# A change to a kernel

A Trainium2 kernel in Tile for eight cores. Each change is traced through the code before it is run; then its result is given, and at the end why.

## The inputs

From the reference program:

~~~python
D_MODEL = 1024
BATCH = 1
SEQ = 256
DEPTH = 2
N_META = 16
BLOCK_Q = 128
HEAD_DIM = 128
FOX_HEADS = 4
SB_HEADS = 4
FOX_WIDTH = FOX_HEADS * HEAD_DIM
SB_WIDTH = SB_HEADS * HEAD_DIM
LRU_WIDTH = 512
LRU_BLOCKS = 8
LRU_BLOCK_DIM = LRU_WIDTH // LRU_BLOCKS
LRU_C = 8.0
CONV_WIDTH = 4
N_BRANCH = 3
D_FF = 2816
N_EXPERTS = 8
TOP_K = 2
D_FF_EXPERT = 3584
N_DENSE = (DEPTH + 1) // 2
N_MOE = DEPTH // 2
RMS_EPS = 1e-6
NEG = -1e30
SPLIT_SIZES = (3 * FOX_WIDTH, FOX_HEADS, 3 * SB_WIDTH, LRU_WIDTH, LRU_WIDTH, N_BRANCH * D_MODEL)
IN_COLS = 3 * FOX_WIDTH + FOX_HEADS + 3 * SB_WIDTH + 2 * LRU_WIDTH + N_BRANCH * D_MODEL
kernel_name = 'hybrid_fox_stickbreak_rglru_moe'
_drawn_inputs = setup_float32
def setup_float32(seed: int = 0) -> dict:
    key = jax.random.key(0)
    ks = iter(jax.random.split(key, 40))
    f32 = jnp.float32
    def nrm(shape, scale):
        return jax.random.normal(next(ks), shape, f32) * scale
    u = jax.random.uniform(next(ks), (DEPTH, LRU_WIDTH), f32, 0.9, 0.999)
    a_base = u ** (1.0 / LRU_C)
    lru_lambda = jnp.log(a_base) - jnp.log1p(-a_base)
    return {
        'x': nrm((BATCH, SEQ, D_MODEL), 1.0),
        'meta_tokens': nrm((N_META, D_MODEL), 1.0),
        'g_mix': 1.0 + nrm((DEPTH, D_MODEL), 0.02),
        'w_in': nrm((DEPTH, D_MODEL, IN_COLS), D_MODEL ** -0.5),
        'b_forget': 3.0 + nrm((DEPTH, FOX_HEADS), 0.5),
        'b_gate': nrm((DEPTH, N_BRANCH * D_MODEL), 0.02),
        'conv_w': nrm((DEPTH, CONV_WIDTH, LRU_WIDTH), CONV_WIDTH ** -0.5),
        'conv_b': nrm((DEPTH, LRU_WIDTH), 0.02),
        'lru_wa': nrm((DEPTH, LRU_BLOCKS, LRU_BLOCK_DIM, LRU_BLOCK_DIM), LRU_BLOCK_DIM ** -0.5),
        'lru_ba': nrm((DEPTH, LRU_WIDTH), 0.02),
        'lru_wx': nrm((DEPTH, LRU_BLOCKS, LRU_BLOCK_DIM, LRU_BLOCK_DIM), LRU_BLOCK_DIM ** -0.5),
        'lru_bx': nrm((DEPTH, LRU_WIDTH), 0.02),
        'lru_lambda': lru_lambda,
        'w_fox_o': nrm((DEPTH, FOX_WIDTH, D_MODEL), FOX_WIDTH ** -0.5),
        'w_sb_o': nrm((DEPTH, SB_WIDTH, D_MODEL), SB_WIDTH ** -0.5),
        'w_lru_o': nrm((DEPTH, LRU_WIDTH, D_MODEL), LRU_WIDTH ** -0.5),
        'w_out': nrm((DEPTH, D_MODEL, D_MODEL), D_MODEL ** -0.5),
        'g_ffn': 1.0 + nrm((DEPTH, D_MODEL), 0.02),
        'ffn_w_gate': nrm((N_DENSE, D_MODEL, D_FF), D_MODEL ** -0.5),
        'ffn_w_up': nrm((N_DENSE, D_MODEL, D_FF), D_MODEL ** -0.5),
        'ffn_w_down': nrm((N_DENSE, D_FF, D_MODEL), D_FF ** -0.5),
        'router_w': nrm((N_MOE, D_MODEL, N_EXPERTS), D_MODEL ** -0.5),
        'moe_w_gate': nrm((N_MOE, N_EXPERTS, D_MODEL, D_FF_EXPERT), D_MODEL ** -0.5),
        'moe_w_up': nrm((N_MOE, N_EXPERTS, D_MODEL, D_FF_EXPERT), D_MODEL ** -0.5),
        'moe_w_down': nrm((N_MOE, N_EXPERTS, D_FF_EXPERT, D_MODEL), D_FF_EXPERT ** -0.5),
        'g_final': 1.0 + nrm((D_MODEL,), 0.02),
    }
def setup_float32(seed=0):
    import zlib
    import numpy as np
    out = dict(_drawn_inputs(seed))
    spreads = {}
    factors = {'b_gate': 2.87, 'lru_ba': 12.923, 'lru_bx': 7.556, 'g_final': 7.935}
    for name, (base, spread) in spreads.items():
        noise = np.random.default_rng([zlib.crc32(name.encode()), seed]).standard_normal(out[name].shape)
        drawn = base * np.exp(spread * noise) if base else spread * noise
        out[name] = __import__('jax').numpy.asarray(drawn.astype(out[name].dtype))
    for name, factor in factors.items():
        out[name] = (out[name] * factor).astype(out[name].dtype)
    return out
def setup_inputs():
    return {k: jnp.asarray(v).astype(jnp.bfloat16) for k, v in setup_float32(0).items()}
~~~

## The kernel

This version passes the check below. Parts that the changes do not touch are left out, as marked.

~~~python
import numpy as np
import concourse.bass as bass
from concourse import mybir
from contextlib import ExitStack
BF = mybir.dt.bfloat16
HF = mybir.dt.float16
F32 = mybir.dt.float32
U32 = mybir.dt.uint32
I32 = mybir.dt.int32
A = mybir.AluOpType
AF = mybir.ActivationFunctionType
AX = mybir.AxisListType
ALL = ("core_a", "core_b", "hbm")
L = 272
NEG = -1e30
EPS = 1e-6
CAP = 96
SCALE = 128 ** -0.5
GELU_C = 0.7978845608028654
LNEXP_SET = 6
SILU_SET = 18
CH = ((0, 128), (1, 128), (2, 16))
def input_shard_spec():
    return {
        "x": (None, None, ALL),
# ... lines 26 to 46 left out
def kernel(tc, ins, outs):
    nc = tc.nc
    V, S, T, P, D = nc.vector, nc.scalar, nc.tensor, nc.gpsimd, nc.sync
    mm = T.matmul
    E = mybir.EngineType
    pid = nc.partition_id()
# ... lines 53 to 65 left out
    bk_t = nc.inline_tensor((same / 1024).astype(np.float32), name="bk_tab")
    def load_table(i):
        S.add_instruction(mybir.InstLoadActFuncSet(
            name=nc.get_next_instruction_name(), engine=E.Activation, ins=[], outs=[], act_func_set_id=i))
    es = ExitStack()
    with es:
        es.enter_context(nc.allow_non_contiguous_dma(reason="small parameter loads"))
        wp = es.enter_context(tc.tile_pool(name="wp", bufs=1))
        cp = es.enter_context(tc.tile_pool(name="cp", bufs=1))
        bp = es.enter_context(tc.tile_pool(name="bp", bufs=1))
        ps = es.enter_context(tc.tile_pool(name="ps", bufs=1, space=bass.MemoryType.PSUM))
        es.enter_context(tc.manual_schedule(engines={E.PE, E.Activation, E.DVE, E.Pool, E.SP}))
        def psa(shape=(128, 512), dt=F32):
            return ps.tile(list(shape), dt, name="psa", tag="a", bufs=4)
        def psb(shape=(128, 512), dt=F32):
            return ps.tile(list(shape), dt, name="psb", tag="b", bufs=2)
        def psc(shape=(128, 512), dt=F32):
            return ps.tile(list(shape), dt, name="psc", tag="c", bufs=2)
        def warm(us):
            t = psb()
            for _ in range(round(us / 0.213)):
                mm(t[:, 0:256], onesb[:], onesb[:].unsqueeze(1).to_broadcast([128, 2, 128]), start=True, stop=True)
        def wslot(tag):
            return wp.tile([128, 12288], BF, name="w" + tag, tag=tag)
        stream = []
        def push(cost, fn):
            stream.append((cost, fn))
        def release(us, after=None):
            first = True
            while stream and us > 0:
                cost, fn = stream.pop(0)
                us -= cost
                d = fn()
                if first and after is not None:
                    tc.add_manual_dep(
                        d.ins, after.ins.name,
                        mybir.DependencyInfo(mybir.DependencyClass.Sync, mybir.DependencyReason.DATA),
                        reason="weight stream pacing")
                first = False
        HG = bp.tile([128, 8, L], HF, name="HG")
        RW = bp.tile([8, 384], HF, name="RW")
        OB = bp.tile([128, 8, L], HF, name="OB")
        LB = bp.tile([64, 8, L], HF, name="LB")
        MB = bp.tile([128, 8, L], HF, name="MB")
        HT = HG[:, :, 0:256].rearrange("p r (t f) -> p r t f", t=2)
        ST = bp.tile([128, 8, 18], F32, name="STB")
        slotD = wp.tile([128, 12288], BF, name="wD", tag="D")
        ACTB = slotD[:, 0:3 * 8 * L].bitcast(HF).rearrange("p (j r t) -> p j r t", j=3, r=8)
        xt = cp.tile([128, 3, 128], BF, name="xt")
        x = ins["x"]
        D.dma_start(out=xt[16:128, 0, :], in_=x[0, 0:112, :])
        S.dma_start(out=xt[0:16, 0, :], in_=ins["meta_tokens"][:, :])
        D.dma_start(out=xt[:, 1, :], in_=x[0, 112:240, :])
        S.dma_start(out=xt[0:16, 2, :], in_=x[0, 240:256, :])
        pc = cp.tile([128, 8], F32, name="pc")
        gm = cp.tile([128, 2], BF, name="gm")
        gf = cp.tile([128, 2], BF, name="gf")
        S.dma_start(out=gm[:], in_=ins["g_mix"].rearrange("l p -> p l"))
        cwb = cp.tile([64, 2, 4], BF, name="cwb")
        pb = cp.tile([128, 3, 2], BF, name="pb")
        wab = cp.tile([64, 2, 2, 64], BF, name="wab")
        bgb = cp.tile([128, 2, 3], BF, name="bgb")
        bfb = cp.tile([1, 2], BF, name="bfb")
        isF, isS, pidc, rowc, negS, mF, mS = (pc[:, i:i + 1] for i in range(7))
        def load_mix(l, tag):
            w = wslot(tag)
            wi = ins["w_in"]
            def part(cost, off, n, dst, c0=0):
                push(cost, lambda: D.dma_start(
                    out=dst[:, :, c0:c0 + n],
                    in_=wi[l, :, bass.ds(off, n)].rearrange("(k p) c -> p k c", p=128)))
# ... lines 137 to 146 left out
            r["f"] = w[:, 10240:10248].rearrange("p (k c) -> p k c", k=8)
            part(0.45, pid % 4 + 1536, 1, r["f"])
            part(0.73, pid * 64 + 3076, 64, r["l"])
            part(0.73, pid * 64 + 3588, 64, r["l"], 64)
            part(1.46, hbase, 128, r["q"])
            part(1.46, hbase + 512, 128, r["k"])
            part(1.46, hbase + 1024, 128, r["v"])
            for b in range(3):
                part(1.46, pid * 128 + (4100 + 1024 * b), 128, r["g"][b])
            push(0.73, lambda: D.dma_start(out=r["lo"], in_=ins["w_lru_o"][l].rearrange("(k p) c -> p k c", p=64)))
            push(0.73, lambda: D.dma_start(out=r["fo"], in_=ins["w_fox_o"][l].rearrange("(k p) c -> p k c", p=128)))
            push(0.73, lambda: D.dma_start(out=r["so"], in_=ins["w_sb_o"][l].rearrange("(k p) c -> p k c", p=128)))
            push(1.46, lambda: D.dma_start(out=r["wo"], in_=ins["w_out"][l].rearrange("(k p) c -> p k c", p=128)))
            return r
        def load_moe(j, tag):
            w = wslot(tag)
            r = (
# ... lines 164 to 167 left out
            for i, n in ((0, "moe_w_gate"), (1, "moe_w_up")):
                for h in range(2):
                    push(1.58, lambda i=i, n=n, h=h: D.dma_start(
                        out=r[i][:, 4 * h:4 * h + 4, :],
                        in_=ins[n][0, 0, 512 * h:512 * h + 512, 512 * j:512 * j + 512].rearrange("(k p) c -> p k c", p=128)))
            for h in range(2):
                push(1.58, lambda h=h: D.dma_start(
                    out=r[2][:, 2 * h:2 * h + 2, :],
                    in_=ins["moe_w_down"][0, 0, 512 * j + 256 * h:512 * j + 256 * h + 256, :].rearrange("(a p) c -> p a c", p=128)))
            return r
        W = {0: load_mix(0, "A")}
# ... lines 179 to 181 left out
        fd = wB[:, 5632:8704].rearrange("p (r j c) -> p r j c", r=8, j=3)
        push(2.2, lambda: D.dma_start(out=fg, in_=ins["ffn_w_gate"][0].rearrange("(k p) c -> p k c", p=128)))
        push(2.2, lambda: D.dma_start(out=fu, in_=ins["ffn_w_up"][0].rearrange("(k p) c -> p k c", p=128)))
        fdsrc = ins["ffn_w_down"][0].rearrange("(r q) c -> r q c", r=8)
        for j, n in CH[0:2] + ((2, 96),):
            push(1.3, lambda j=j, n=n: D.dma_start(
                out=fd[0:n, :, j, :], in_=fdsrc[:, 128 * j:128 * j + n, :].rearrange("r p c -> p r c")))
        W[1] = load_mix(1, "C")
        G = [load_moe(0, "g0"), load_moe(1, "g1")]
        release(1.9)
        for i, n in enumerate(("lru_wa", "lru_wx")):
            D.dma_start(out=wab[:, :, i, :], in_=ins[n].rearrange("l o i j -> i (l o) j"))
        D.dma_start(out=pb[0:64, 2, :], in_=ins["lru_lambda"].rearrange("l c -> c l"))
        S.dma_start(out=pc[:], in_=percore_t[bass.ds(pid, 1), :, :].rearrange("o p c -> p (o c)"))
        S.dma_start(out=bfb[:], in_=ins["b_forget"][:, bass.ds(pid % 4, 1)].rearrange("l o -> o l"))
        S.dma_start(out=cwb[:], in_=ins["conv_w"].rearrange("l j c -> c l j"))
        def small_loads():
            for a, n, i in ((0, "conv_b", 0), (64, "conv_b", 0), (0, "lru_ba", 1), (64, "lru_bx", 1)):
                D.dma_start(out=pb[a:a + 64, i, :], in_=ins[n].rearrange("l c -> c l"))
        def late_loads():
            for l in range(2):
                D.dma_start(out=bgb[:, l, :], in_=ins["b_gate"][l].rearrange("(b c p) -> p b c", b=3, p=128)[:, :, bass.ds(pid, 1)].rearrange("p b c -> p (b c)"))
            D.dma_start(out=gf[:], in_=ins["g_ffn"][:, bass.ds(pid * 128, 128)].rearrange("l p -> p l"))
        onesb = cp.tile([128, 128], BF, name="onesb")
        P.memset(onesb[:], 1.0)
        identb = cp.tile([128, 128], BF, name="identb")
        P.affine_select(out=identb[:], in_=onesb[:], pattern=[[-1, 128]], compare_op=A.is_equal, fill=0.0, base=0, channel_multiplier=1)
        onesf = cp.tile([128, 128], F32, name="onesf")
        P.memset(onesf[:], 1.0)
        onecol = onesf[:, 0:1]
        epsc = cp.tile([128, 1], F32, name="epsc")
        P.memset(epsc[:], EPS)
        rnb = cp.tile([8, 128], BF, name="rnb")
        P.memset(rnb[:], 1.0)
        P.memset(RW[:], 0.0)
        zerob = cp.tile([128, 128], BF, name="zerob")
        P.memset(zerob[:], 0.0)
        gmf = cp.tile([128, 2], F32, name="gmf")
        V.tensor_copy(out=gmf[:], in_=gm[:])
        hT = bp.tile([128, L], F32, name="hT")
        hps = psa([128, L], BF)
        T.transpose(hps[:, 0:128], xt[:, 0, :], identb[:])
        T.transpose(hps[:, 128:256], xt[:, 1, :], identb[:])
        T.transpose(hps[:, 256:272], xt[0:16, 2, :], identb[0:16, 0:16])
        V.tensor_copy(out=hT[:], in_=hps[:])
        NS = 24
        cc = es.enter_context(tc.collective(
            replica_groups=[list(range(8))],
            shared_outs=[HG[:], RW[:], OB[:], LB[:], MB[:], ST[:], slotD[:]], sems=NS))
        semi = [0]
        def bcast(out, in_, **kw):
            s = cc.sems[semi[0]]
            semi[0] += 1
            inc = cc.remote_dma_broadcast_einops(out, in_, remote_sem=s, **kw)
            cc.wait_inc(s, inc, acquire=[out])
        mpctx = tc.tile_pool(name="mp", bufs=1)
        mp = mpctx.__enter__()
        def rsqrt(out, in_, scale=1.0):
            S.activation(out=out, in_=in_, func=AF.Ln, bias=epsc[0:out.shape[0]], scale=scale)
            return S.activation(out=out, in_=out, func=AF.Exp, scale=-0.5)
        def sigmoid_tail(t):
            S.activation(out=t, in_=t, func=AF.Ln, bias=onecol[0:t.shape[0]])
            S.activation(out=t, in_=t, func=AF.Exp, scale=-1.0)
        def norm_send(g):
            hg = mp.tile([128, L], HF, name="hg")
            ih = V.tensor_scalar(out=hg[:], in0=hT[:], scalar1=g, scalar2=None, op0=A.mult)
            sq = mp.tile([128, L], BF, name="sq")
            S.activation(out=sq[:], in_=hT[:], func=AF.Square)
            bcast(HG[:], hg[:], repeat="R p f -> S p R f")
            rp = psc([1, L])
            mm(rp[:], onesb[:, 0:1], sq[:], start=True, stop=True)
            row = mp.tile([1, L], HF, name="row")
            i = V.tensor_scalar(out=row[:], in0=rp[:], scalar1=1.0 / 1024, scalar2=None, op0=A.mult)
            bcast(RW[:, 0:L], row[:], repeat="R p f -> S (R p) f")
            warm(2.6)
            return ih, i
        def proj(wt, kk=8, src=HG):
            t = psa([wt.shape[2], L])
            for k in range(kk):
                mm(t[:], wt[:, k, :], src[:, k, :], start=(k == 0), stop=(k == kk - 1))
            return t
        def rbc_start():
            rp = psc([128, L])
            mm(rp[:], rnb[:], RW[:, 0:L], start=True, stop=True)
            rbc = mp.tile([128, L], F32, name="rbc")
            rsqrt(rbc[:], rp[:])
            return rbc
        def consts2():
            c = {}
            c["identf"] = cp.tile([128, 128], F32, name="identf")
            c["maskT"] = cp.tile([128, 128], BF, name="maskT")
            P.affine_select(out=c["maskT"][:], in_=zerob[:], pattern=[[1, 128]], compare_op=A.is_ge, fill=NEG, base=0, channel_multiplier=-1)
            V.scalar_tensor_tensor(out=c["maskT"][:], in0=identb[:], scalar=negS, in1=c["maskT"][:], op0=A.mult, op1=A.add)
            c["id2"] = cp.tile([64, 2, 64], BF, name="id2")
            for i in range(2):
                P.tensor_copy(out=c["id2"][:, i, :], in_=identb[0:64, 0:64])
            cw = cp.tile([64, 2, 4], F32, name="cw")
            V.tensor_copy(out=cw[:], in_=cwb[:])
            c["cw"] = cw
            c["dg"] = cp.tile([64, 2, 4, 128], BF, name="dg")
            for j in range(4):
                V.tensor_scalar(out=c["dg"][:, 0, j, :], in0=c["id2"][:].rearrange("p a b -> p (a b)"), scalar1=cw[:, 0, j:j + 1], scalar2=None, op0=A.mult)
            c["maskS"] = cp.tile([128, 128], BF, name="maskS")
            P.affine_select(out=c["maskS"][:], in_=zerob[:], pattern=[[-1, 128]], compare_op=A.is_ge, fill=NEG, base=0, channel_multiplier=1)
            triS = cp.tile([128, 128], BF, name="triS")
            P.affine_select(out=triS[:], in_=onesb[:], pattern=[[-1, 128]], compare_op=A.is_ge, fill=0.0, base=0, channel_multiplier=1)
            c["triS"] = cp.tile([128, 128], BF, name="triSm")
            P.tensor_scalar(out=c["triS"][:], in0=triS[:], scalar1=mS, scalar2=None, op0=A.mult)
            c["oneS"] = cp.tile([128, 128], BF, name="oneSm")
            P.tensor_scalar(out=c["oneS"][:], in0=onesb[:], scalar1=mS, scalar2=None, op0=A.mult)
            pf = cp.tile([128, 3, 2], F32, name="pf")
            V.tensor_copy(out=pf[:, 0:2, :], in_=pb[:, 0:2, :])
            V.tensor_copy(out=pf[0:64, 2, :], in_=pb[0:64, 2, :])
            c["cb"] = pf[:, 0, :]
            nba = cp.tile([128, 2], F32, name="nba")
            V.tensor_scalar(out=nba[:], in0=pf[:, 1, :], scalar1=-1.0, scalar2=None, op0=A.mult)
            c["nba"] = nba
            bfn = cp.tile([1, 2], F32, name="bfn")
            V.tensor_scalar(out=bfn[:], in0=bfb[:], scalar1=-1.0, scalar2=None, op0=A.mult)
            c["bfn"] = bfn
            c1 = cp.tile([64, 2, 2], F32, name="c1")
            y0 = cp.tile([64, 2], F32, name="y0")
            y1 = cp.tile([64, 2], F32, name="y1")
            V.tensor_scalar(out=y0[:], in0=pf[0:64, 2, :], scalar1=-1.0, scalar2=None, op0=A.mult)
            V.tensor_scalar(out=y1[:], in0=y0[:], scalar1=40.0, scalar2=None, op0=A.min)
            S.activation(out=y1[:], in_=y1[:], func=AF.Exp)
            S.activation(out=y1[:], in_=y1[:], func=AF.Ln, bias=onecol[0:64])
            V.tensor_tensor(out=y1[:], in0=y1[:], in1=y0[:], op=A.max)
            V.tensor_scalar(out=c1[:, 0, :], in0=y1[:], scalar1=-8.0, scalar2=None, op0=A.mult)
            V.tensor_scalar(out=c1[:, 1, :], in0=y1[:], scalar1=-16.0, scalar2=None, op0=A.mult)
            c["c1"] = c1
            return c
        def consts3(c):
            bg = cp.tile([128, 2, 3], F32, name="bg")
            V.tensor_scalar(out=bg[:], in0=bgb[:], scalar1=-1.0, scalar2=None, op0=A.mult)
            c["bg"] = bg
            gff = cp.tile([128, 2], F32, name="gff")
            V.tensor_copy(out=gff[:], in_=gf[:])
            c["gff"] = gff
            for j in range(4):
                P.tensor_scalar(out=c["dg"][:, 1, j, :], in0=c["id2"][:].rearrange("p a b -> p (a b)"), scalar1=c["cw"][:, 1, j:j + 1], scalar2=None, op0=A.mult)
        C = {}
        blk = ((0, 0, 272, 0), (1, 128, 144, 272), (2, 256, 16, 416))
        K = (128, 128, 16)
        def mixer(l, rel):
            w = W[l]
# ... lines 328 to 331 left out
                load_table(LNEXP_SET)
            rel("norm", i0)
            if l == 0:
                late_loads()
                C.update(consts2())
            rbc = rbc_start()
            cpz = psc([128, 4])
            for j in range(3):
                mm(cpz[:, j:j + 1], RW[:, 128 * j:128 * j + 128], rnb[:, 0:1], start=True, stop=True)
            rcol = mp.tile([128, 3], F32, name="rcol")
            rsqrt(rcol[:], cpz[:, 0:3])
            fps = psc([1, L])
            for k in range(8):
                mm(fps[:], w["f"][:, k, :], HG[:, k, :], start=(k == 0), stop=(k == 7))
            lp = proj(w["l"])
            fy = mp.tile([1, L], F32, name="fy")
            V.scalar_tensor_tensor(out=fy[:], in0=fps[:], scalar=-1.0, in1=rbc[0:1, :], op0=A.mult, op1=A.mult)
            fm = mp.tile([1, L], F32, name="fm")
            V.tensor_scalar(out=fm[:], in0=fy[:], scalar1=C["bfn"][:, l:l + 1], scalar2=40.0, op0=A.add, op1=A.min)
            S.activation(out=fm[:], in_=fm[:], func=AF.Exp)
            S.activation(out=fm[:], in_=fm[:], func=AF.Ln, bias=onecol[0:1])
            xg = mp.tile([128, 3 + L], HF, name="xgl")
            P.memset(xg[0:64, 0:3], 0.0)
            V.tensor_tensor(out=xg[:, 3:3 + L], in0=lp[:], in1=rbc[:], op=A.mult)
            gx = xg[64:128, 3:3 + L]
            qp = proj(w["q"])
            V.scalar_tensor_tensor(out=fy[:], in0=fy[:], scalar=C["bfn"][:, l:l + 1], in1=fm[:], op0=A.add, op1=A.max)
            qT = mp.tile([128, L], HF, name="qT")
            V.scalar_tensor_tensor(out=qT[:], in0=qp[:], scalar=SCALE, in1=rbc[:], op0=A.mult, op1=A.mult)
            kp = proj(w["k"])
            V.tensor_tensor_scan(out=fm[:], data0=onesf[0:1, 0:1].to_broadcast([1, L]), data1=fy[:], initial=0.0, op0=A.mult, op1=A.add)
            kT = mp.tile([128, 384], HF, name="kT")
            P.memset(kT[:, L:384], 0.0)
            V.tensor_tensor(out=kT[:, 0:L], in0=kp[:], in1=rbc[:], op=A.mult)
            chi = mp.tile([1, L], BF, name="chi")
            clo = mp.tile([1, L], BF, name="clo")
            V.tensor_scalar(out=chi[:], in0=fm[:], scalar1=isF[0:1], scalar2=None, op0=A.mult)
            V.scalar_tensor_tensor(out=clo[:], in0=fm[:], scalar=isF[0:1], in1=chi[:], op0=A.mult, op1=A.subtract)
            up = psa([128, L])
            for j in range(4):
                mm(up[:], C["dg"][:, l, j, :], xg[0:64, j:j + L], start=(j == 0), stop=(j == 3))
            u = mp.tile([128, L], HF, name="u")
            S.activation(out=u[:], in_=up[:], func=AF.Identity, bias=C["cb"][:, l:l + 1])
            g2t = mp.tile([128, L], F32, name="g2")
            g2 = g2t[64:128, :]
            P.tensor_tensor(out=g2, in0=gx, in1=gx, op=A.mult)
            P.tensor_scalar(out=g2, in0=g2, scalar1=0.044715, scalar2=1.0, op0=A.mult, op1=A.add)
            P.tensor_tensor(out=g2, in0=g2, in1=gx, op=A.mult)
            zt = psc([128, 432])
            for j, q0, n, c in blk:
                mm(zt[:, c:c + n], kT[:, 128 * j:128 * j + 128], qT[:, q0:L], start=(j == 0), stop=False, skip_group_check=True)
                nd = min(n, 128)
                mm(zt[:, c:c + nd], identb[:], C["maskT"][:, 0:nd], start=False, stop=(j == 2), skip_group_check=True)
            zc = mp.tile([128, 432], F32, name="zc")
            V.tensor_scalar(out=zc[:], in0=zt[:], scalar1=40.0, scalar2=None, op0=A.min)
            ri = psa([128, L])
            mm(ri[:], wab[:, l, :, :].rearrange("p a b -> p (a b)"), u[0:64, :], start=True, stop=True)
            sg = mp.tile([128, L], F32, name="sg")
            S.activation(out=sg[:], in_=ri[:], func=AF.Exp, scale=-1.0, bias=C["nba"][:, l:l + 1])
            S.activation(out=zc[:], in_=zc[:], func=AF.Exp)
            S.activation(out=sg[:], in_=sg[:], func=AF.Ln, bias=onecol)
            S.activation(out=zc[:], in_=zc[:], func=AF.Ln, bias=onecol)
            S.activation(out=sg[:], in_=sg[:], func=AF.Exp, scale=-1.0)
            s0 = psb([128, 384])
            s1 = psb([16, L])
            sblk = ((s0, 0, 0, 128, 128), (s0, 128, 128, 128, 256), (s1, 0, 256, 16, 272))
            for (t, c, q0, nq, nk) in sblk:
                o = t[0:nq, c:c + nk]
                mm(o, qT[:, q0:q0 + nq], kT[:, 0:nk], start=True, stop=False)
                mm(t[0:nq, c + q0:c + q0 + nq], identb[0:nq, 0:nq], C["maskS"][0:nq, 0:nq], start=False, stop=False)
                mm(o, onesb[0:1, 0:nq], chi[:, 0:nk], start=False, stop=False)
                mm(o, onesb[0:1, 0:nq], clo[:, 0:nk], start=False, stop=True)
            mx = mp.tile([128, 3], BF, name="mx")
            V.tensor_reduce(out=mx[:, 0:1], in_=s0[:, 0:128], axis=AX.X, op=A.max)
            V.tensor_reduce(out=mx[:, 1:2], in_=s0[:, 128:384], axis=AX.X, op=A.max)
            V.tensor_reduce(out=mx[0:16, 2:3], in_=s1[:], axis=AX.X, op=A.max)
            vp = psa([128, 3, 128])
            def vproj(j, n):
                for k in range(8):
                    mm(vp[0:n, j, :], HG[:, k, 128 * j:128 * j + n], w["v"][:, k, :], start=(k == 0 and j < 2), stop=(k == 7), skip_group_check=True)
            vproj(0, 128)
            mT = mp.tile([128, 432], HF, name="mT")
            V.tensor_tensor(out=mT[:], in0=zc[:], in1=zt[:], op=A.max)
            for j, q0, n, c in blk:
                for cx in (chi, clo):
                    mm(zt[0:K[j], c:c + n], cx[:, 128 * j:128 * j + K[j]], onesb[0:1, 0:1].to_broadcast([1, n]), start=False, stop=False, skip_group_check=True)
            mrp = psb([1, L])
            for j, n in CH:
                mm(mrp[:, 128 * j:128 * j + n], mx[0:n, j:j + 1], identb[0:n, 0:n], start=True, stop=True)
            mrow = mp.tile([1, L], BF, name="mrow")
            V.tensor_scalar(out=mrow[:], in0=mrp[:], scalar1=mF[0:1], scalar2=None, op0=A.mult)
            vproj(1, 128)
            for j, q0, n, c in blk:
                for i in range(j, 3):
                    a0 = (0, 128, 256)[i]
                    lt = (C["triS"] if i == j else C["oneS"])[0:K[i], :]
                    mm(zt[:, c + a0 - q0:c + n], lt, mT[0:K[i], blk[i][3]:blk[i][3] + L - a0], start=False, stop=False, skip_group_check=True)
            for j, q0, n, c in blk:
                mm(zt[:, c:c + n], onesb[0:1, :], mrow[:, q0:L], start=False, stop=True, skip_group_check=True)
            av = mp.tile([64, L], F32, name="av")
            th = mp.tile([64, L], F32, name="th")
            S.activation(out=th[:], in_=sg[0:64, :], func=AF.Exp, scale=C["c1"][:, 1, l:l + 1])
            S.activation(out=g2, in_=g2, func=AF.Exp, scale=-2 * GELU_C)
            V.tensor_scalar(out=th[:], in0=th[:], scalar1=1.0, scalar2=None, op0=A.min)
            pT = mp.tile([128, 432], HF, name="pT")
            S.activation(out=pT[:], in_=zt[:], func=AF.Exp)
            mm(vp[:, 2, :], zerob[:], HG[:, 0, 0:128], start=True, stop=True)
            vproj(2, 16)
            vt = mp.tile([128, 3, 128], HF, name="vt")
            V.tensor_tensor(out=vt[:], in0=vp[:], in1=rcol[:].unsqueeze(2).to_broadcast([128, 3, 128]), op=A.mult)
            S.activation(out=th[:], in_=th[:], func=AF.Ln, scale=-1.0, bias=onecol[0:64])
            S.activation(out=av[:], in_=sg[0:64, :], func=AF.Exp, scale=C["c1"][:, 0, l:l + 1])
            S.activation(out=th[:], in_=th[:], func=AF.Exp, scale=0.5)
            g3 = mp.tile([64, L], F32, name="g3")
            S.activation(out=g2, in_=g2, func=AF.Ln, bias=onecol[64:128])
            S.activation(out=g2, in_=g2, func=AF.Exp, scale=-1.0)
            P.tensor_tensor(out=g3[:], in0=g2, in1=gx, op=A.mult)
            tg = mp.tile([64, L], F32, name="tg")
            V.tensor_tensor(out=tg[:], in0=sg[64:128, :], in1=u[64:128, :], op=A.mult)
            dp = psa([128, L])
            op = psa([128, L])
            for j, q0, n, c in blk:
                mm(dp[:, q0:L], onesb[0:K[j], :], pT[0:K[j], c:c + n], start=(j == 0), stop=(j == 2))
            for j, q0, n, c in blk:
                mm(op[:, q0:L], vt[0:K[j], j, :], pT[0:K[j], c:c + n], start=(j == 0), stop=(j == 2))
            den = zc[:, 0:L]
            S.activation(out=den, in_=dp[:], func=AF.Ln, scale=isF, bias=isS)
            S.activation(out=den, in_=den, func=AF.Exp, scale=-1.0)
            V.tensor_tensor(out=tg[:], in0=tg[:], in1=th[:], op=A.mult)
            oT = mp.tile([128, L], HF, name="oT")
            i2 = V.tensor_tensor(out=oT[:], in0=op[:], in1=den, op=A.mult)
            bcast(OB[:], oT[:], repeat="R p f -> S p R f")
            rel("o", i2)
            V.tensor_tensor_scan(out=th[:], data0=av[:], data1=tg[:], initial=0.0, op0=A.mult, op1=A.add)
            lo = mp.tile([64, L], HF, name="lo")
            i3 = V.tensor_tensor(out=lo[:], in0=th[:], in1=g3[:], op=A.mult)
            bcast(LB[:], lo[:], repeat="R p f -> S p R f")
            rel("l", i3)
            gp = [None] * 3
            gt = mp.tile([128, 3, L], F32, name="gt")
            for b in range(3):
                gp[b] = proj(w["g"][b])
            if l == 0:
                consts3(C)
            for b in range(3):
                V.tensor_tensor(out=gt[:, b, :], in0=gp[b][:], in1=rbc[:], op=A.mult)
                S.activation(out=gt[:, b, :], in_=gt[:, b, :], func=AF.Exp, scale=-1.0, bias=C["bg"][:, l, b:b + 1])
            sigmoid_tail(gt[:].rearrange("p a b -> p (a b)"))
            yf = proj(w["fo"], 4, OB)
            m0 = mp.tile([128, L], HF, name="m0")
            m1 = mp.tile([128, L], HF, name="m1")
            V.tensor_tensor(out=m0[:], in0=gt[:, 0, :], in1=yf[:], op=A.mult)
            ysb = proj(w["so"], 4, OB[:, 4:8, :])
            V.tensor_tensor(out=m1[:], in0=gt[:, 1, :], in1=ysb[:], op=A.mult)
            V.tensor_tensor(out=m0[:], in0=m0[:], in1=m1[:], op=A.add)
            yl = proj(w["lo"], 8, LB)
            m2 = mp.tile([128, L], HF, name="m2")
            V.tensor_tensor(out=m2[:], in0=gt[:, 2, :], in1=yl[:], op=A.mult)
            mg = mp.tile([128, L], HF, name="mg")
            i4 = V.tensor_tensor(out=mg[:], in0=m2[:], in1=m0[:], op=A.add)
            bcast(MB[:], mg[:], repeat="R p f -> S p R f")
            rel("m", i4)
            warm(2.2)
            dp2 = proj(w["wo"], 8, MB)
            V.tensor_tensor(out=hT[:], in0=dp2[:], in1=hT[:], op=A.add)
        plan0 = {"hg": 1.4, "norm": 18.6, "o": 0, "l": 5.0, "m": 3.0}
        mixer(0, lambda k, i: release(plan0[k], i))
        ih, i0 = norm_send(C["gff"][:, 0:1])
        release(6.2, i0)
        rbc = None
        act = mp.tile([128, 3, L], HF, name="act")
        gt = mp.tile([128, 3, L], F32, name="gt")
        for j, n in ((0, 128), (1, 128), (2, 96)):
            gp = psa([128, L])
            for k in range(8):
                mm(gp[0:n, :], fg[:, k, 128 * j:128 * j + n], HG[:, k, :], start=(k == 0), stop=(k == 7))
            if j == 0:
                rbc = rbc_start()
                load_table(SILU_SET)
            up = psa([128, L])
            for k in range(8):
                mm(up[0:n, :], fu[:, k, 128 * j:128 * j + n], HG[:, k, :], start=(k == 0), stop=(k == 7))
            us = mp.tile([128, L], HF, name="m0")
            V.tensor_tensor(out=gt[0:n, j, :], in0=gp[0:n, :], in1=rbc[0:n, :], op=A.mult)
            ts = mp.tile([128, L], HF, name="m1")
            S.activation(out=ts[0:n, :], in_=gt[0:n, j, :], func=AF.Silu)
            V.tensor_tensor(out=us[0:n, :], in0=up[0:n, :], in1=rbc[0:n, :], op=A.mult)
            i1 = V.tensor_tensor(out=act[0:n, j, :], in0=us[0:n, :], in1=ts[0:n, :], op=A.mult)
            bcast(ACTB[0:n, j, :, :], act[0:n, j, :], repeat="R p f -> S p R f")
        load_table(LNEXP_SET)
        release(2.5, i1)
        fp = psa([128, L])
        first = True
        for j, n in ((0, 128), (1, 128), (2, 96)):
            for r in range(8):
                mm(fp[:], fd[0:n, r, j, :], ACTB[0:n, j, r, :], start=first, stop=(j == 2 and r == 7))
                first = False
        V.tensor_tensor(out=hT[:], in0=fp[:], in1=hT[:], op=A.add)
        G += [load_moe(2, "A"), load_moe(3, "B"), load_moe(4, "D")]
        g8 = cp.tile([128, 8], BF, name="g8")
        D.dma_start(out=g8[:], in_=ins["g_ffn"][1:2, :].rearrange("o (k p) -> p (o k)", p=128))
        rwb = cp.tile([128, 8], BF, name="rwb")
        D.dma_start(out=rwb[:], in_=ins["router_w"][0, :, :])
        gF = cp.tile([128, 256], BF, name="gF")
        for t in range(2):
            for q in range(4):
                D.dma_start(out=gF[64 * t + 16 * q:64 * t + 16 * q + 16, :], in_=ins["g_final"][256 * q:256 * q + 256].partition_broadcast(16))
        Bk = cp.tile([128, 128], F32, name="Bk")
        D.dma_start(out=Bk[:], in_=bk_t[:, :])
# ... lines 541 to 544 left out
        ep = es.enter_context(tc.tile_pool(name="ep", bufs=1, reuse_waits="tile"))
        iota = cp.tile([128, 128], F32, name="iota")
        P.iota(iota[:], pattern=[[1, 128]], base=0, channel_multiplier=0, allow_small_or_imprecise_dtypes=True)
        triX = cp.tile([128, 128], BF, name="triX")
        P.affine_select(out=triX[:], in_=onesb[:], pattern=[[1, 128]], compare_op=A.is_gt, fill=0.0, base=0, channel_multiplier=-1)
        identh = cp.tile([128, 128], HF, name="identh")
        P.tensor_copy(out=identh[:], in_=identb[:])
        hx = hT[:, 16:L]
        gc = C["gff"][:, 1:2]
        hb = ep.tile([128, 256], HF, name="hb")
        V.tensor_copy(out=hb[:], in_=hx)
        sqf = ep.tile([128, 256], HF, name="sqf")
        S.activation(out=sqf[:], in_=hx, func=AF.Square, scale=0.125)
        hhi = ep.tile([128, 256], HF, name="hhi")
        V.tensor_scalar(out=hhi[:], in0=hx, scalar1=gc, scalar2=None, op0=A.mult)
        hlo = ep.tile([128, 256], HF, name="hlo")
        V.scalar_tensor_tensor(out=hlo[:], in0=hx, scalar=gc, in1=hhi[:], op0=A.mult, op1=A.subtract)
# ... lines 562 to 570 left out
        sts = ep.tile([128, 18], F32, name="sts")
        V.tensor_copy(out=sts[:], in_=stp[:].rearrange("p a b -> p (a b)"))
        bcast(ST[:], sts[:], repeat="R p f -> S p R f")
        htok = ep.tile([128, 2, 128], HF, name="htok")
# ... lines 575 to 578 left out
        Er = ep.tile([128, 1024], HF, name="Er")
        io2 = ep.tile([128, 1024], F32, name="io2")
        P.iota(io2[:], pattern=[[1, 1024]], base=0, channel_multiplier=0, allow_small_or_imprecise_dtypes=True)
        P.tensor_scalar(out=Er[:], in0=io2[:], scalar1=rowc, scalar2=None, op0=A.is_equal)
        sm = ep.tile([128, 2, 9], F32, name="sm")
        V.tensor_reduce(out=sm[:].rearrange("p a b -> p (a b)"), in_=ST[:].rearrange("p r f -> p f r"), axis=AX.X, op=A.add)
        rt = ep.tile([128, 2], F32, name="rt")
        rsqrt(rt[:], sm[:, :, 8], 64.0 / 1024)
        m8 = ep.tile([128, 2, 8], F32, name="m8")
        i8 = ep.tile([128, 2, 8], U32, name="i8")
# ... lines 589 to 592 left out
        ixf = ep.tile([128, 2, 2], F32, name="ixf")
        V.tensor_copy(out=ixf[:], in_=i8[:, :, 0:2])
        se = ep.tile([128, 2, 2], F32, name="se")
        V.tensor_scalar(out=se[:], in0=ixf[:], scalar1=pidc, scalar2=None, op0=A.is_equal)
        selb = ep.tile([128, 2], BF, name="selb")
        V.tensor_tensor(out=selb[:], in0=se[:, :, 0], in1=se[:, :, 1], op=A.add)
# ... lines 599 to 602 left out
        rs = ep.tile([128, 2], F32, name="rs")
        V.tensor_tensor(out=rs[:], in0=rt[:], in1=selb[:], op=A.mult)
        pos = ep.tile([128, 2], F32, name="pos")
        V.tensor_copy(out=pos[:], in_=pp[:, 0:2])
        Sg = ep.tile([128, 2, CAP], HF, name="Sg")
        for t in range(2):
            V.tensor_scalar(out=Sg[:, t, :], in0=iota[:, 0:CAP], scalar1=pos[:, t:t + 1], scalar2=rs[:, t:t + 1], op0=A.is_equal, op1=A.mult)
        xg = ep.tile([128, 8, CAP], HF, name="xg")
# ... lines 611 to 616 left out
        dd = ep.tile([128, 2], F32, name="dd")
        V.tensor_tensor(out=dd[:], in0=m8[:, :, 1], in1=m8[:, :, 0], op=A.subtract)
        V.tensor_tensor(out=dd[:], in0=dd[:], in1=rt[:], op=A.mult)
        S.activation(out=dd[:], in_=dd[:], func=AF.Exp)
        load_table(SILU_SET)
        p1 = ep.tile([128, 2], F32, name="p1")
        V.tensor_scalar(out=p1[:], in0=dd[:], scalar1=1.0, scalar2=None, op0=A.add)
        V.reciprocal(out=p1[:], in_=p1[:])
        wt = ep.tile([128, 2], F32, name="wt")
        V.tensor_tensor(out=wt[:], in0=dd[:], in1=se[:, :, 1], op=A.mult)
        V.tensor_tensor(out=wt[:], in0=wt[:], in1=se[:, :, 0], op=A.add)
        V.tensor_tensor(out=wt[:], in0=wt[:], in1=p1[:], op=A.mult)
        Sw = ep.tile([128, 2, CAP], HF, name="Sw")
        for t in range(2):
            V.tensor_scalar(out=Sw[:, t, :], in0=iota[:, 0:CAP], scalar1=pos[:, t:t + 1], scalar2=wt[:, t:t + 1], op0=A.is_equal, op1=A.mult)
        SwT = ep.tile([CAP, 2, 128], HF, name="SwT")
        yps = [psb([CAP, 512]), psb([CAP, 512])]
        acs = {}
        def down(j):
            ac = acs.pop(j)
            wd = G[j][2]
            for a in range(4):
                for h in range(2):
                    mm(yps[h][:], ac[:, a, :], wd[:, a, 512 * h:512 * h + 512], start=(j == 0 and a == 0), stop=(j == 6 and a == 3))
        for j in range(7):
# ... lines 642 to 647 left out
            sl = ep.tile([128, 4, CAP], F32, name="sl", bufs=2)
# ... lines 649 to 652 left out
            ac = ep.tile([128, 4, CAP], HF, name="ac", bufs=2)
# ... lines 654 to 672 left out
        y = ep.tile([CAP, 1024], HF, name="y")
        V.tensor_copy(out=y[:, 0:512], in_=yps[0][:])
        S.copy(out=y[:, 512:1024], in_=yps[1][:])
        part = ep.tile([128, 2, 1024], HF, name="part")
# ... lines 677 to 686 left out
        ss = ep.tile([128, 1], F32, name="ss")
        junk = ep.tile([128, 256], BF, name="junk")
        S.activation(out=junk[:], in_=hp[:], func=AF.Square, accum_out=ss[:])
        nps = psc([128, 4])
        mm(nps[:, 0:1], Bk[:], ss[:], start=True, stop=True)
        rf = ep.tile([128, 1], F32, name="rf")
        rsqrt(rf[:], nps[:, 0:1])
        fin = ep.tile([128, 256], BF, name="fin")
        V.scalar_tensor_tensor(out=fin[:], in0=hp[:], scalar=rf[:], in1=gF[:], op0=A.mult, op1=A.mult)
        F = MB[:, :, 0:256].bitcast(BF)
# ... lines 697 to 704 left out
~~~

## The check

Each version is built for the chip and then run in the instruction-level simulator with its race detector on. The run must end, and the outputs must be finite and agree with the reference within bounds. A version can fail by a data race, a semaphore race, a deadlock, NaN or inf, wrong values, a read of memory that it has not written, or a refusal by the build. The simulator fills memory that was never written with NaN and refuses most reads of bytes that still belong to an earlier tile. Tile gives a tile its slot at its first write; tiles of one tag take their slots in the order in which the code first writes them, while other ready work may be reordered; a deadlock over slots is found when the kernel is built. The race detector takes semaphore waits and drains, with what follows from them, as order. Queue order serves between TensorE's matmuls and transposes, except in the row-tile case below; on another engine it does not order a compute instruction's write after an earlier compute instruction's read, whatever the distance. It also counts as data races, when nothing orders them, two engines on one PSUM bank and 32-partition quadrant, reads included; two matmuls from different row tiles of one tiling mode into one bank and quadrant; and two Pool instructions in which different Q7 cores both read or both write the same 16 partitions, the cores being counted from each operand's start partition. A wait on an engine's compute instruction covers its earlier compute instructions. Most reads of SBUF or PSUM bytes last written under another tensor's name are refused, padding included.

## Change 1, to the kernel above

~~~diff
--- before.py
+++ after.py
@@ -198,10 +198,11 @@
         def small_loads():
             for a, n, i in ((0, "conv_b", 0), (64, "conv_b", 0), (0, "lru_ba", 1), (64, "lru_bx", 1)):
                 D.dma_start(out=pb[a:a + 64, i, :], in_=ins[n].rearrange("l c -> c l"))
+            late_loads()
         def late_loads():
             for l in range(2):
-                D.dma_start(out=bgb[:, l, :], in_=ins["b_gate"][l].rearrange("(b c p) -> p b c", b=3, p=128)[:, :, bass.ds(pid, 1)].rearrange("p b c -> p (b c)"))
-            D.dma_start(out=gf[:], in_=ins["g_ffn"][:, bass.ds(pid * 128, 128)].rearrange("l p -> p l"))
+                S.dma_start(out=bgb[:, l, :], in_=ins["b_gate"][l].rearrange("(b c p) -> p b c", b=3, p=128)[:, :, bass.ds(pid, 1)].rearrange("p b c -> p (b c)"))
+            S.dma_start(out=gf[:], in_=ins["g_ffn"][:, bass.ds(pid * 128, 128)].rearrange("l p -> p l"))
         onesb = cp.tile([128, 128], BF, name="onesb")
         P.memset(onesb[:], 1.0)
         identb = cp.tile([128, 128], BF, name="identb")
@@ -321,6 +322,9 @@
             for j in range(4):
                 P.tensor_scalar(out=c["dg"][:, 1, j, :], in0=c["id2"][:].rearrange("p a b -> p (a b)"), scalar1=c["cw"][:, 1, j:j + 1], scalar2=None, op0=A.mult)
         C = {}
+        chi, clo, mrow = (cp.tile([128, L], BF, name=n) for n in ("chi", "clo", "mrow"))
+        for t in (chi, clo, mrow):
+            V.memset(t[:], 0.0)
         blk = ((0, 0, 272, 0), (1, 128, 144, 272), (2, 256, 16, 416))
         K = (128, 128, 16)
         def mixer(l, rel):
@@ -332,8 +336,12 @@
                 load_table(LNEXP_SET)
             rel("norm", i0)
             if l == 0:
-                late_loads()
                 C.update(consts2())
+            gp = [None] * 3
+            gt = mp.tile([128, 3, L], F32, name="gt")
+            def gate_in(b):
+                V.tensor_tensor(out=gt[:, b, :], in0=gp[b][:], in1=rbc[:], op=A.mult)
+                S.activation(out=gt[:, b, :], in_=gt[:, b, :], func=AF.Exp, scale=-1.0, bias=C["bg"][:, l, b:b + 1])
             rbc = rbc_start()
             cpz = psc([128, 4])
             for j in range(3):
@@ -363,10 +371,8 @@
             kT = mp.tile([128, 384], HF, name="kT")
             P.memset(kT[:, L:384], 0.0)
             V.tensor_tensor(out=kT[:, 0:L], in0=kp[:], in1=rbc[:], op=A.mult)
-            chi = mp.tile([1, L], BF, name="chi")
-            clo = mp.tile([1, L], BF, name="clo")
-            V.tensor_scalar(out=chi[:], in0=fm[:], scalar1=isF[0:1], scalar2=None, op0=A.mult)
-            V.scalar_tensor_tensor(out=clo[:], in0=fm[:], scalar=isF[0:1], in1=chi[:], op0=A.mult, op1=A.subtract)
+            V.tensor_scalar(out=chi[0:1, :], in0=fm[:], scalar1=isF[0:1], scalar2=None, op0=A.mult)
+            V.scalar_tensor_tensor(out=clo[0:1, :], in0=fm[:], scalar=isF[0:1], in1=chi[0:1, :], op0=A.mult, op1=A.subtract)
             up = psa([128, L])
             for j in range(4):
                 mm(up[:], C["dg"][:, l, j, :], xg[0:64, j:j + L], start=(j == 0), stop=(j == 3))
@@ -385,7 +391,6 @@
             zc = mp.tile([128, 432], F32, name="zc")
             V.tensor_scalar(out=zc[:], in0=zt[:], scalar1=40.0, scalar2=None, op0=A.min)
             ri = psa([128, L])
-            mm(ri[:], wab[:, l, :, :].rearrange("p a b -> p (a b)"), u[0:64, :], start=True, stop=True)
             sg = mp.tile([128, L], F32, name="sg")
             S.activation(out=sg[:], in_=ri[:], func=AF.Exp, scale=-1.0, bias=C["nba"][:, l:l + 1])
             S.activation(out=zc[:], in_=zc[:], func=AF.Exp)
@@ -396,38 +401,41 @@
             s1 = psb([16, L])
             sblk = ((s0, 0, 0, 128, 128), (s0, 128, 128, 128, 256), (s1, 0, 256, 16, 272))
             for (t, c, q0, nq, nk) in sblk:
-                o = t[0:nq, c:c + nk]
-                mm(o, qT[:, q0:q0 + nq], kT[:, 0:nk], start=True, stop=False)
-                mm(t[0:nq, c + q0:c + q0 + nq], identb[0:nq, 0:nq], C["maskS"][0:nq, 0:nq], start=False, stop=False)
-                mm(o, onesb[0:1, 0:nq], chi[:, 0:nk], start=False, stop=False)
-                mm(o, onesb[0:1, 0:nq], clo[:, 0:nk], start=False, stop=True)
+                mm(t[0:nq, c:c + nk], qT[:, q0:q0 + nq], kT[:, 0:nk], start=(c == 0), stop=False, skip_group_check=True)
+                mm(t[0:nq, c + q0:c + q0 + nq], identb[0:nq, 0:nq], C["maskS"][0:nq, 0:nq], start=False, stop=False, skip_group_check=True)
+            vp = psa([128, 3, 128])
+            def vproj(j, n):
+                for k in range(8):
+                    mm(vp[0:n, j, :], HG[:, k, 128 * j:128 * j + n], w["v"][:, k, :], start=(k == 0 and j < 2), stop=(k == 7), skip_group_check=True)
+            mm(ri[:], wab[:, l, :, :].rearrange("p a b -> p (a b)"), u[0:64, :], start=True, stop=True)
+            vproj(0, 128)
+            vproj(1, 128)
+            for cx in (chi, clo):
+                for (t, c, q0, nq, nk) in sblk:
+                    mm(t[0:nq, c:c + nk], onesb[:, 0:nq], cx[:, 0:nk], start=False, stop=(cx is clo), skip_group_check=True)
+            mm(vp[:, 2, :], zerob[:], HG[:, 0, 0:128], start=True, stop=True)
+            vproj(2, 16)
+            gp[0] = proj(w["g"][0])
             mx = mp.tile([128, 3], BF, name="mx")
             V.tensor_reduce(out=mx[:, 0:1], in_=s0[:, 0:128], axis=AX.X, op=A.max)
             V.tensor_reduce(out=mx[:, 1:2], in_=s0[:, 128:384], axis=AX.X, op=A.max)
             V.tensor_reduce(out=mx[0:16, 2:3], in_=s1[:], axis=AX.X, op=A.max)
-            vp = psa([128, 3, 128])
-            def vproj(j, n):
-                for k in range(8):
-                    mm(vp[0:n, j, :], HG[:, k, 128 * j:128 * j + n], w["v"][:, k, :], start=(k == 0 and j < 2), stop=(k == 7), skip_group_check=True)
-            vproj(0, 128)
             mT = mp.tile([128, 432], HF, name="mT")
             V.tensor_tensor(out=mT[:], in0=zc[:], in1=zt[:], op=A.max)
-            for j, q0, n, c in blk:
-                for cx in (chi, clo):
-                    mm(zt[0:K[j], c:c + n], cx[:, 128 * j:128 * j + K[j]], onesb[0:1, 0:1].to_broadcast([1, n]), start=False, stop=False, skip_group_check=True)
             mrp = psb([1, L])
             for j, n in CH:
                 mm(mrp[:, 128 * j:128 * j + n], mx[0:n, j:j + 1], identb[0:n, 0:n], start=True, stop=True)
-            mrow = mp.tile([1, L], BF, name="mrow")
-            V.tensor_scalar(out=mrow[:], in0=mrp[:], scalar1=mF[0:1], scalar2=None, op0=A.mult)
-            vproj(1, 128)
+            V.tensor_scalar(out=mrow[0:1, :], in0=mrp[:], scalar1=mF[0:1], scalar2=None, op0=A.mult)
+            for j, q0, n, c in blk:
+                for cx in (chi, clo):
+                    mm(zt[0:K[j], c:c + n], cx[:, 128 * j:128 * j + K[j]], onesb[:, 0:1].to_broadcast([128, n]), start=False, stop=False, skip_group_check=True)
             for j, q0, n, c in blk:
                 for i in range(j, 3):
                     a0 = (0, 128, 256)[i]
                     lt = (C["triS"] if i == j else C["oneS"])[0:K[i], :]
                     mm(zt[:, c + a0 - q0:c + n], lt, mT[0:K[i], blk[i][3]:blk[i][3] + L - a0], start=False, stop=False, skip_group_check=True)
             for j, q0, n, c in blk:
-                mm(zt[:, c:c + n], onesb[0:1, :], mrow[:, q0:L], start=False, stop=True, skip_group_check=True)
+                mm(zt[:, c:c + n], onesb[:], mrow[:, q0:L], start=False, stop=True, skip_group_check=True)
             av = mp.tile([64, L], F32, name="av")
             th = mp.tile([64, L], F32, name="th")
             S.activation(out=th[:], in_=sg[0:64, :], func=AF.Exp, scale=C["c1"][:, 1, l:l + 1])
@@ -435,28 +443,36 @@
             V.tensor_scalar(out=th[:], in0=th[:], scalar1=1.0, scalar2=None, op0=A.min)
             pT = mp.tile([128, 432], HF, name="pT")
             S.activation(out=pT[:], in_=zt[:], func=AF.Exp)
-            mm(vp[:, 2, :], zerob[:], HG[:, 0, 0:128], start=True, stop=True)
-            vproj(2, 16)
             vt = mp.tile([128, 3, 128], HF, name="vt")
             V.tensor_tensor(out=vt[:], in0=vp[:], in1=rcol[:].unsqueeze(2).to_broadcast([128, 3, 128]), op=A.mult)
+            if l == 0:
+                consts3(C)
+            gate_in(0)
             S.activation(out=th[:], in_=th[:], func=AF.Ln, scale=-1.0, bias=onecol[0:64])
             S.activation(out=av[:], in_=sg[0:64, :], func=AF.Exp, scale=C["c1"][:, 0, l:l + 1])
             S.activation(out=th[:], in_=th[:], func=AF.Exp, scale=0.5)
             g3 = mp.tile([64, L], F32, name="g3")
-            S.activation(out=g2, in_=g2, func=AF.Ln, bias=onecol[64:128])
-            S.activation(out=g2, in_=g2, func=AF.Exp, scale=-1.0)
-            P.tensor_tensor(out=g3[:], in0=g2, in1=gx, op=A.mult)
             tg = mp.tile([64, L], F32, name="tg")
             V.tensor_tensor(out=tg[:], in0=sg[64:128, :], in1=u[64:128, :], op=A.mult)
             dp = psa([128, L])
             op = psa([128, L])
             for j, q0, n, c in blk:
                 mm(dp[:, q0:L], onesb[0:K[j], :], pT[0:K[j], c:c + n], start=(j == 0), stop=(j == 2))
+            gp[1] = psa([128, L])
+            def g1part(k0):
+                for k in range(k0, k0 + 4):
+                    mm(gp[1][:], w["g"][1][:, k, :], HG[:, k, :], start=(k == 0), stop=(k == 7))
+            g1part(0)
             for j, q0, n, c in blk:
                 mm(op[:, q0:L], vt[0:K[j], j, :], pT[0:K[j], c:c + n], start=(j == 0), stop=(j == 2))
+            g1part(4)
+            gp[2] = proj(w["g"][2])
             den = zc[:, 0:L]
             S.activation(out=den, in_=dp[:], func=AF.Ln, scale=isF, bias=isS)
             S.activation(out=den, in_=den, func=AF.Exp, scale=-1.0)
+            S.activation(out=g2, in_=g2, func=AF.Ln, bias=onecol[64:128])
+            S.activation(out=g2, in_=g2, func=AF.Exp, scale=-1.0)
+            P.tensor_tensor(out=g3[:], in0=g2, in1=gx, op=A.mult)
             V.tensor_tensor(out=tg[:], in0=tg[:], in1=th[:], op=A.mult)
             oT = mp.tile([128, L], HF, name="oT")
             i2 = V.tensor_tensor(out=oT[:], in0=op[:], in1=den, op=A.mult)
@@ -467,16 +483,10 @@
             i3 = V.tensor_tensor(out=lo[:], in0=th[:], in1=g3[:], op=A.mult)
             bcast(LB[:], lo[:], repeat="R p f -> S p R f")
             rel("l", i3)
-            gp = [None] * 3
-            gt = mp.tile([128, 3, L], F32, name="gt")
-            for b in range(3):
-                gp[b] = proj(w["g"][b])
-            if l == 0:
-                consts3(C)
-            for b in range(3):
-                V.tensor_tensor(out=gt[:, b, :], in0=gp[b][:], in1=rbc[:], op=A.mult)
-                S.activation(out=gt[:, b, :], in_=gt[:, b, :], func=AF.Exp, scale=-1.0, bias=C["bg"][:, l, b:b + 1])
-            sigmoid_tail(gt[:].rearrange("p a b -> p (a b)"))
+            gate_in(1)
+            gate_in(2)
+            sigmoid_tail(gt[:, 0:2, :].rearrange("p a b -> p (a b)"))
+            sigmoid_tail(gt[:, 2, :])
             yf = proj(w["fo"], 4, OB)
             m0 = mp.tile([128, L], HF, name="m0")
             m1 = mp.tile([128, L], HF, name="m1")
~~~

### Trace

1. The hunks in order.
   - Loads: `small_loads` now ends with `late_loads()`, whose three DMAs (`bgb` twice, `gf`) move from `D` to `S`.
   - Constants: `chi`, `clo`, `mrow` become 128-partition BF tiles in `cp`, zeroed by `V.memset`, shared by both layers.
   - Mixer head: the `late_loads()` call goes; `gp`, `gt` and a closure `gate_in(b)` are defined before `rbc`.
   - `chi`/`clo` writes go to row 0 only.
   - `mm(ri[:], wab...)` is removed from its place just under `ri = psa([128, L])`.
   - Score loop: `start=(c == 0)`; `vp` and `vproj` move up; `mm(ri...)` is inserted there; the chi/clo adds contract over 128 rows; `gp[0]` is projected.
   - The zt adds and the mrow add contract over 128 rows and are reordered.
   - vt region: `consts3` and `gate_in(0)` come earlier; the g2 tail comes later; `gp[1]` is split around `op`; `gp[2]` follows.
   - End: `gate_in(1)`, `gate_in(2)`, and two calls to `sigmoid_tail`.

2. Loads. Is `late_loads` defined when `small_loads` runs? It is a closure name bound in `kernel`; `small_loads` needs it only when called. The call site is not in the printed lines (norm_send has no such call; lines 328 to 331 of the mixer are left out), so where it runs is not judged. `bgb` and `gf` are read only in `consts3`, which in layer 0 comes after the scores. A DMA issued from ACT is an ordinary HWDGE DMA, so the operand side is legal.

3. Zeroed tiles. Who writes rows 1 to 127 of `chi`? `V.memset(t[:], 0.0)` writes all 128 rows by 272 columns, before either mixer call. Row 0 is then overwritten by `V.tensor_scalar(out=chi[0:1, :], ...)`. With `onesb[:, 0:nq]` as stationary operand [128, nq] and `cx[:, 0:nk]` as moving operand [128, nk], the product is the sum over rows, which is row 0 plus 127 zeros. That equals the old one-row product. In layer 1 only row 0 is rewritten, and Tile tracks that write against layer 0's matmul reads. The values hold.

4. `gate_in` reads `rbc`, which is assigned in the same function after the definition and before the first call. `C["bg"]` is read in `gate_in(0)`, after `consts3(C)` when l is 0, and it already exists when l is 1. Closed by the line `consts3(C)` directly above `gate_in(0)`.

5. The `ri` tile. The remaining text after the removal, in code order, is:
   `zc = mp.tile(...)`, `V.tensor_scalar(out=zc[:], in0=zt[:], ...)`, `ri = psa([128, L])`, `sg = mp.tile(...)`, `S.activation(out=sg[:], in_=ri[:], func=AF.Exp, scale=-1.0, bias=C["nba"][:, l:l + 1])`.
   Was that activation also moved? In the diff it stands as an unchanged context line, and no hunk re-adds it lower down. Where does the only writer of `ri` now stand? After `s0`, `s1`, the score loop, `vp` and `def vproj`: `mm(ri[:], wab[:, l, :, :]..., u[0:64, :], start=True, stop=True)`. So the code reads `ri` first and writes it later.

6. Could Tile put them the right way round? Dependencies follow the traced order of accesses. The activation is traced first, so there is no earlier write for a read-after-write edge. The later matmul is traced as a write after a read, so it waits for the activation or, at most, is ordered behind it. Nothing can make the activation take the matmul's result.

7. What does the read meet? A tile gets its slot at its first write, and at the activation `ri` has none. Its [128, 272] F32 region in tag "a" has no bytes written under that name. In layer 0 the four slots of tag "a" have held `hps`, `lp`, `qp`, `kp` and `up`, so whichever bank is taken holds another tile's data. In every case it is a read of bytes never written as `ri`. The same happens on the first trip (l = 0), with no data condition in front of it.

8. What depends on it? `sg` feeds the Ln and Exp, then `th`, `av` and `tg`, hence `lo` and the LB broadcast. Even without a refusal, the gate values would be wrong, so the fault is not harmless.

9. Score bank `s0`. With c = 0 the first matmul has start true and covers all four quadrants, so `first_mm` clears the bits of the whole bank there. The second group's matmul at c = 128 has start false and finds clear bits in columns 128 to 383, so it overwrites. The mask and chi/clo matmuls then add. `s1` has c = 0 and 16 rows, so start is true in its own bank. The group writes are sound by the Trainium skill's PSUM page, which gives exactly this idiom for disjoint columns.

10. `vp` bank. `vproj(0)` and `vproj(1)` each start with a clear, the second after the first is complete, and the zero matmul onto `vp[:, 2, :]` clears bits but not data. `vproj(2, 16)` has start false and adds onto zeros whose bits the zero matmul set. Nothing accumulates later in columns 0 to 255, so their values survive.

11. Tag "a" slots. After `vp` come `gp[0]`, `dp`, `gp[1]`, `op`, `gp[2]`. `vp` is released by the `vt` multiply and `gp[0]` by `gate_in(0)`, both traced before `dp` is written. `dp`, `gp[1]`, `op`, `gp[2]` then fill four slots, and the next tile, `yf`, needs `dp`, freed by the `den` activation. No cycle shows in that chain.

12. The zt additions come after `mT` reads `zt`, as they did. `mrow` is written from `mrp` before its matmul. `g2` is now finished later, yet before `lo` reads `g3`. These close.

13. Weighing. The moved `mm(ri...)` against the unmoved reading activation is certain on every schedule and is met in layer 0. It is a read of a tile before any write of it. The builder might object while tracing a read of a tile without a slot, but the nature of the fault is still an unwritten read. No earlier fault was found in the printed lines. The forecast is a failure by a read of memory not written, or still another tile's.

Verdict before the run: it reads memory that it has not written, or goes out of bounds (chance of passing: 3 in 100).

### Result

The version read memory that it had not written, or went out of bounds.

~~~text
concourse.bass_interp.WorkerFailure: Worker process crashed during simulation: 1 (exit code 1), 2 (exit code 1), 3 (exit code 1), 4 (exit code 1), 5 (exit code 1), 6 (exit code 1), 7 (exit code 1), 8 (exit code 1)
Worker 1 raised RuntimeError: Attempt to read data for psum tensor psa_361 (id: 12) accessed memory that's potentially conflicting with
- psa_296 (line 79, id: 7)
(The other workers' errors are in this exception's `raised`, and on stderr.)
~~~

## Trying a fix

Steps 5 to 7 found it: `psa_361` (id 12) is likely `ri`, and `psa_296` (id 7, line 79) an earlier tag "a" tile. The repair must trace the matmul before its reader; moving the activations down keeps the new TensorE order.

~~~diff
--- before.py
+++ after.py
@@ -392,10 +392,4 @@
             V.tensor_scalar(out=zc[:], in0=zt[:], scalar1=40.0, scalar2=None, op0=A.min)
             ri = psa([128, L])
-            sg = mp.tile([128, L], F32, name="sg")
-            S.activation(out=sg[:], in_=ri[:], func=AF.Exp, scale=-1.0, bias=C["nba"][:, l:l + 1])
-            S.activation(out=zc[:], in_=zc[:], func=AF.Exp)
-            S.activation(out=sg[:], in_=sg[:], func=AF.Ln, bias=onecol)
-            S.activation(out=zc[:], in_=zc[:], func=AF.Ln, bias=onecol)
-            S.activation(out=sg[:], in_=sg[:], func=AF.Exp, scale=-1.0)
             s0 = psb([128, 384])
             s1 = psb([16, L])
@@ -409,4 +403,10 @@
                     mm(vp[0:n, j, :], HG[:, k, 128 * j:128 * j + n], w["v"][:, k, :], start=(k == 0 and j < 2), stop=(k == 7), skip_group_check=True)
             mm(ri[:], wab[:, l, :, :].rearrange("p a b -> p (a b)"), u[0:64, :], start=True, stop=True)
+            sg = mp.tile([128, L], F32, name="sg")
+            S.activation(out=sg[:], in_=ri[:], func=AF.Exp, scale=-1.0, bias=C["nba"][:, l:l + 1])
+            S.activation(out=zc[:], in_=zc[:], func=AF.Exp)
+            S.activation(out=sg[:], in_=sg[:], func=AF.Ln, bias=onecol)
+            S.activation(out=zc[:], in_=zc[:], func=AF.Ln, bias=onecol)
+            S.activation(out=sg[:], in_=sg[:], func=AF.Exp, scale=-1.0)
             vproj(0, 128)
             vproj(1, 128)
~~~

The matmul now gives `ri` its slot and value before the first activation reads it, and both `zc` activations still precede `mT`. In tag "a" the writes run `ri`, `vp`, `gp[0]`, `dp`, `gp[1]`, `op`, `gp[2]`; each reused slot has its last reader traced earlier, so no cycle shows. What remains is a second fault in the regrouped score or gate matmuls, or in the left-out call of `small_loads`; that risk looks small. Chance of passing: 88 in 100.

The patched version passed the check.

The pass confirms that `ri` had been read before its write; that `psa_361` is `ri` follows, since the patch moves readers of no other `psa` tile. It does not test the order on a chip, where the patched version was not run. This cures the fault and keeps the later matmul. The two `zc` activations stay behind the read of `ri`, as they were written before, and that read now needs a matmul that TensorE reaches only after the first score matmuls. The other place to mend would be to put the matmul back above its reader, which would take back its move.

## Why change 1 failed

The deciding rule is the check's refusal of bytes that still belong to an earlier tile; the missing edge comes from the code's order. In the passing kernel the matmul stood directly before `sg` and its activation.

A chip would be harmed too: the Exp would take stale PSUM data into `sg`, then `th`, `av` and `tg`. No chip run is shown.

The trace in hindsight. The forecast was right. Steps 5 to 7 decided it.

Step 10 holds: `vproj(0, 128)` writes columns 0 to 127 with all 8 products before `vproj(1, 128)` clears bits, not data, so the values survive.

Step 7's list "`hps`, `lp`, `qp`, `kp` and `up`" counts five tiles for four slots, which is correct with reuse. The one met is most likely `lp`: by the order of first writes `up` reuses the slot of `hps` and `ri` that of `lp`. The ids agree if they count PSUM tiles in code order, since `lp`, `qp`, `kp`, `up`, `zt`, `ri` would then run from 7 to 12.

Step 2 left the call of `small_loads` unjudged, since its lines are left out. The patched version keeps the loads, the zeroed rows and the gate reordering as the change wrote them, and it passes, so the simulator finds no fault in them.

To carry over. When a diff moves the instruction that first writes a tile, find every reader of that tile, in the unchanged context lines too, and check that the write still comes first in the written order.
